# A change to a kernel

A Trainium2 kernel in raw Bass. Each change is traced through the code before it is run; then its result is given, and at the end why.

## The inputs

From the reference program:

~~~python
D_MODEL = 1024
BATCH = 1
SEQ = 512
DEPTH = 2
CHUNK = 64
HEAD_DIM = 64
ROPE_THETA = 10000.0
EPS = 1e-6
NEG_INF = -1e30
A_Q_HEADS = 8
A_KV_HEADS = 2
A_WINDOW = 128
A_WIN_CHUNKS = A_WINDOW // CHUNK
B_HEADS = 8
B_PREV_CHUNKS = 8
B_MAX_REL = 128
C_HEADS = 8
C_V_DIM = 2 * HEAD_DIM
Q_BLOCK = 128
A_Q = A_Q_HEADS * HEAD_DIM
A_KV = A_KV_HEADS * HEAD_DIM
A_W = A_Q
B_W = B_HEADS * HEAD_DIM
EVEN_IN = A_Q + 2 * A_KV + A_W + 4 * B_W
EVEN_MIX = A_W + B_W
C_QK = C_HEADS * 2 * HEAD_DIM
C_W = C_HEADS * C_V_DIM
ODD_IN = 2 * C_QK + 2 * C_W
N_EVEN = (DEPTH + 1) // 2
N_ODD = DEPTH // 2
EVEN_SIZES = (A_Q, A_KV, A_KV, A_W, B_W, B_W, B_W, B_W)
N_A_LAYERS = DEPTH // 2
N_B_LAYERS = DEPTH - N_A_LAYERS
DN_ALPHA = (2 * DEPTH) ** 0.25
DN_BETA = (8 * DEPTH) ** -0.25
SSD_EXPAND = 2
SSD_D_INNER = SSD_EXPAND * D_MODEL
SSD_HEAD_DIM = 64
SSD_N_HEADS = SSD_D_INNER // SSD_HEAD_DIM
SSD_N_GROUPS = 8
SSD_HEADS_PER_GROUP = SSD_N_HEADS // SSD_N_GROUPS
SSD_D_STATE = 128
def setup_inputs(seed=0):
    out = dict(first_inputs(seed))
    for name, value in second_inputs(seed + 1).items():
        if name != "x":
            out[name + "_2"] = value
    return out
def setup_inputs(seed=0):
    import zlib
    import numpy as np
    out = dict(_drawn_inputs(seed))
    spreads = {}
    factors = {'ev_norm': 8.0,
     'ev_a_q_norm': 8.0,
     'ev_a_k_norm': 8.0,
     'ev_a_sinks': 8.0,
     'ev_b_q_norm': 8.0,
     'ev_b_k_norm': 8.0,
     'od_norm': 3.398,
     'od_q_norm': 6.374,
     'od_k_norm': 6.62,
     'od_lambda_k1': 3.255,
     'od_lambda_k2': 5.13,
     'od_subln': 7.354,
     'ssd_conv_b_2': 50.256,
     'ssd_D_2': 27.32,
     'ssd_norm_g_2': 25.755,
     'kv_norm_g_2': 8.0,
     'kv_up_k_2': 2.795,
     'q_norm_g_2': 8.0,
     'ffn_conv_b_2': 6.657}
    for name, (base, spread) in spreads.items():
        noise = np.random.default_rng([zlib.crc32(name.encode()), seed]).standard_normal(out[name].shape)
        drawn = base * np.exp(spread * noise) if base else spread * noise
        out[name] = __import__('jax').numpy.asarray(drawn.astype(out[name].dtype))
    for name, factor in factors.items():
        out[name] = (out[name] * factor).astype(out[name].dtype)
    return out
~~~

## The kernel

This version passes the check below. Parts that the changes do not touch are left out, as marked.

~~~python
import math
from contextlib import ExitStack
from dataclasses import dataclass, field
import concourse.bass as bass
from concourse import mybir
import numpy as np
F32 = mybir.dt.float32
F32R = mybir.dt.float32r
I32 = mybir.dt.int32
ACT = mybir.ActivationFunctionType
ALU = mybir.AluOpType
AX = mybir.AxisListType
# ... lines 13 to 17 left out
NWR = 3
# ... lines 19 to 44 left out
def cols(ap, k, n=128):
    return ap[:, k * n:(k + 1) * n]
# ... lines 47 to 80 left out
        self.ap, self.freed, self.idle = ap, [], True
class Use:
    def __init__(self, slot):
        self.slot, self.ap, self.freed, self.ready = slot, slot.ap, slot.freed, []
        slot.freed, slot.idle = [], False
    def release(self, *ends):
        self.slot.freed, self.slot.idle = list(ends), True
class Ring:
    def __init__(self, slots):
        self.slots = slots
    def free(self, n=1):
        return sum(s.idle for s in self.slots) >= n
def ring(aps, freed=()):
    out = Ring([Slot(a) for a in aps])
    for s in out.slots:
        s.freed = list(freed)
# ... lines 97 to 108 left out
class Unit:
    bank: object
    done: tuple = None
# ... lines 112 to 125 left out
class Plan:
    def __init__(self, mem, T, weights):
        self.mem, self.T = mem, T
# ... lines 129 to 133 left out
        self.idle = {n: 0.0 for n in STEPS}
        self.ends = {}
        self.tasks = None
        self.slots = slots = [Slot(a) for a in mem["psum"]]
        self.pj, self.aux, self.sb = Ring(slots[0:2]), Ring([slots[2], slots[5]]), Ring(slots[3:5])
        self.at, self.ob = Ring(slots[3:6]), Ring(slots[6:8])
        self.pj3, self.ob3 = Ring(slots[0:3]), Ring(slots[5:8])
        self.tmp, self.long = ring(mem["tmp"]), ring(mem["long"])
# ... lines 142 to 181 left out
    def put(self, kind, *o):
        name = ENGINE[kind]
        self.steps[name].append((kind, o))
        self.place[kind].append(len(self.steps[name]))
        step = (kind, len(self.place[kind]))
        t = max(self.idle[name], self.ready(kind, o)) + self.length(kind, o)
        self.idle[name] = t - (OVERLAP if name in ("act", "dve") else 0)
        self.ends[step] = t + (PE_DEEP if name == "pe" else 0)
        return step
    def forward(self, task, got=None):
# ... lines 192 to 194 left out
    def start(self, rank, gen):
        task = Task(rank, gen)
        at = next((i for i, t in enumerate(self.tasks) if t.rank > rank), len(self.tasks))
        self.tasks.insert(at, task)
        try:
            self.forward(task)
        except StopIteration:
            self.tasks.remove(task)
    def run(self, *gens):
# ... lines 204 to 234 left out
    def at_once(self, gen):
        got = None
        while True:
            try:
                step = gen.send(got)
            except StopIteration as e:
                return e.value
            if callable(step):
                assert step()
                got = None
            else:
                got = self.put(*step)
    def take(self, ring):
        return Use(min((s for s in ring.slots if s.idle), key=lambda s: self.when(s.freed)))
    def taken(self, ring):
        while not ring.free():
            yield ring.free
        return self.take(ring)
# ... lines 253 to 260 left out
        over = [self.w[m - NSTAGE].hi, self.w[m - NSTAGE].lo] if m >= NSTAGE else []
        w.loaded = self.put(f"w_in{m % NSTAGE}", w, over)
    def next_split(self):
# ... lines 264 to 266 left out
        used = self.when(self.w[m - NWR].used) if m >= NWR else 0.0
# ... lines 268 to 274 left out
        over = [self.w[m - NWR].used] if m >= NWR else []
# ... lines 276 to 284 left out
    def weight(self, src, ahead=NWR):
        n = len(self.seen)
        self.seen.append(src)
        if len(self.weights) <= n:
            self.weights.append(src)
        if self.tasks is None:
            self.presplit(n + ahead)
        while self.nsplit <= n:
            yield lambda: self.nsplit > n
        return self.w[n]
    def proj(self, x, srcs):
        return self.at_once(self.proj_g(x, srcs))
    def proj_g(self, x, srcs):
        u = Unit((yield from self.taken(self.pj)))
        k0, total = 0, sum(s.shape[1] for s in srcs)
        for src in srcs:
            w = yield from self.weight(src)
            for k in range(src.shape[1]):
                kk = k0 + k
                while x.t[kk] is None:
                    yield lambda: x.t[kk] is not None
                u.done = w.used = yield ("mm", u, w, k, x, kk, kk == 0, kk == total - 1)
# ... lines 307 to 340 stand in the diff
            w = yield from self.weight(src)
            n = src.shape[2]
# ... lines 343 to 356 left out
    def rms(self, srcs, toks, gcol, n, eps, H, L, freed, bank=None):
# ... lines 358 to 370 left out
        out, xs, ends = [], [], []
# ... lines 372 to 398 left out
        out, kept, hi, ends = [], [], [], []
# ... lines 400 to 411 left out
    def halves_g(self, src, ready, dst, parts, freed=()):
        his, ends = [], []
# ... lines 414 to 417 left out
        dst.ready = ends
        return ends
    def split_q_g(self, src, ready, dst):
        h0, h1, l0, l1 = dst.ap
        up, down = slice(0, 64), slice(64, 128)
# ... lines 423 to 440 left out
        g.ready = [b]
# ... lines 442 to 457 left out
        dst.ready = [b3]
# ... lines 459 to 465 left out
        pt.ready = [(yield (on, pt, tb, t, 128 * n))]
# ... lines 467 to 470 left out
        self.P, self.res = P, P.mem["res"]
        self.tok, self.c, self.after = {}, {}, {}
    def center(self, k):
        P, x = self.P, self.res[:, k, :]
# ... lines 475 to 477 left out
        s.ready = [(yield ("csq", s, x, self.c[k]))]
        self.after[k] = list(s.ready)
# ... lines 480 to 501 left out
        bank.ready = [t]
    def add(self, k, tok):
        P, res = self.P, self.res
# ... lines 505 to 536 left out
class Splits:
    def __init__(self, P, freed):
        self.P, self.freed, self.t = P, freed, []
    def add(self, k, tok):
        mem = self.P.mem
        self.t.append((yield from self.P.split_g(mem["res"][:, k, :], mem["xh"][:, k, :], mem["xl"][:, k, :], [tok],
                                                 self.freed())))
class SquareStats:
    def __init__(self, P):
        self.P, self.acc = P, None
    def add(self, k, tok):
        P = self.P
        s = yield from P.taken(P.tmp)
        s.ready = [(yield ("sq", s, P.mem["res"][:, k, :], tok))]
        if self.acc is None:
            self.acc = s
        else:
            t = yield ("acc", self.acc.ap, s, self.acc.ready, s.ready)
            s.release(t)
            self.acc.ready = [t]
        if k == 7:
            self.bank = Use(P.at.slots[0])
# ... lines 559 to 565 stand in the diff
            while toks[k] is None:
                yield lambda: toks[k] is not None
            yield from stats.add(k, toks[k])
# ... lines 569 to 575 stand in the diff
    for j, u in enumerate(us):
        P.start(2, post(j, u))
    for j in range(wide, 8):
        u = yield from P.proj_g(y, srcs(j))
        P.start(2, post(j, u))
    return toks
# ... lines 582 to 587 left out
    expd: tuple = None
class Gates:
# ... lines 590 to 596 stand in the diff
    def bring(self, j, u):
        self.raw[j] = yield ("gate_in", self.sg[:, j, :], u, self.over)
        u.bank.release(self.raw[j])
        if j % 2:
            P = self.P
            P.put("table", "silu_and_others", [])
            for i in (j - 1, j):
                self.t[i] = P.put("gate_s", self.sg[:, i, :], self.raw[i])
            P.put("table", "natural_log_exp_and_others", [])
class Halves:
    def __init__(self, P, n):
        self.P, self.n, self.small = P, n, n <= 256
    def banks(self):
        P, n = self.P, self.n
        if self.small:
            self.uses = [(yield from P.taken(P.sb))]
            both = blocks(self.uses[0].ap, 256)
        else:
            while not P.sb.free(2):
                yield lambda: P.sb.free(2)
            self.uses = [Use(s) for s in P.sb.slots]
            both = P.mem["sb"]
        self.s = both[:, :, 0:n]
# ... lines 620 to 630 left out
def even_layer(P):
    mem, T = P.mem, P.T
# ... lines 633 to 636 left out
        P.zeroed = [P.put("zero", z) for z in (h0[64:128, :], h1[0:64, :], l0[64:128, :], l1[0:64, :])]
# ... lines 638 to 640 left out
    gates = Gates(P, mem["e_sg"], [])
# ... lines 642 to 652 left out
    got = {}
# ... lines 654 to 667 left out
        bank = yield from P.taken(P.aux)
# ... lines 669 to 676 left out
    def stream():
        yield from prep(0, 12, "a_kn", True, "k", ks)
        yield from prep(0, 8, "a_qn", True, "q", qs)
        u = yield from P.proj_g(x, [T["e_av"]])
        P.start(5, va_post(u))
        us = []
        for r in (P.at, P.at, P.at, P.ob):
            us.append(Unit((yield from P.taken(r))))
        yield from P.proj_tok_g(x, [T["e_bv"][j] for j in range(4)], us)
        for b in range(4):
            P.start(5, vb_post(b, us[b]))
        for fb in range(1, 8):
            if fb < 4:
                yield from prep(fb, 8 + fb, "a_qn", True, "q", qs)
# ... lines 691 to 700 stand in the diff
            t = yield ("sink_x", sx, mn.ap, negsink(fb), ends + [tneg])
            t = yield ("sink", sx.ap, t)
            t = yield ("sums", sm.ap, sx.ap, [t] + ends)
            sx.release(t)
            ends = ends + [t]
        t = yield ("rec", sm.ap, ends)
        o = yield from P.taken(P.tmp)
        t = yield ("o_n", o, ob, 64, sm.ap, ends + [t])
        mn.release(t)
        sm.release(t)
        f = yield ("feat", ob, o, t)
        o.release(f)
        while gates.t[fb] is None:
            yield lambda: gates.t[fb] is not None
        v = yield from P.taken(P.tmp)
        e = yield ("y_g", v, ob, None, gates.sg[:, fb, :], f, gates.t[fb])
        ob.release(e)
        yt[fb] = yield from P.split_g(v.ap, yH[:, fb, :], yL[:, fb, :], [e], [])
        v.release(yt[fb])
    def back(fb, i, kb0, halves, tiles, ob, mn, sm, ends):
        nb = halves.n // 128
        for hs in ([(0, 1)] if halves.small else [(0,), (1,)]):
            pt, t = yield from P.flip_g([cols(halves.p[hh], b) for hh in hs for b in range(nb)], nb * len(hs),
                                        [tiles[hh].expd for hh in hs], pts)
            if hs[-1]:
                for u in halves.p_uses:
                    u.release(t, *([] if halves.small else [t0]))
            t0 = t
            for at, hh in enumerate(hs):
                vs = [va[:, kb0 + b, hh * 64:hh * 64 + 64] if fb < 4 else
                      vb[:, kb0 + b, (2 * fb - 8 + hh) * 64:(2 * fb - 7 + hh) * 64] for b in range(nb)]
                t = yield ("pv", ob, (2 * i + hh) * 64, 64, [pt.ready, tv],
                           [cols(pt.ap, at * nb + b) for b in range(nb)], vs)
                ends.append(t)
            pt.release(t)
        if len(ends) == 16:
            P.start(2, finish(fb, ob, mn, sm, ends))
    def attend():
        while len(tv) < 5 or len(tb) < 8:
            yield lambda: len(tv) == 5 and len(tb) == 8
        for fb in range(8):
# ... lines 742 to 747 left out
            mn, sm = (yield from P.taken(rl)), (yield from P.taken(rl))
            ends = []
            for i in range(4):
# ... lines 751 to 758 left out
                                     [q.ready, k.ready, P.zeroed], n)))
                if i == 3:
# ... lines 761 to 766 stand in the diff
                        t = [(yield ("mask", g.s[64:128, :, 0:64], t))]
                else:
# ... lines 769 to 782 left out
                for u in g.uses:
                    u.release(*(a.expd for a in tiles))
# ... lines 785 to 791 stand in the diff
    mem, T = P.mem, P.T
    res, H, L = mem["res"], mem["xh"], mem["xl"]
# ... lines 794 to 796 left out
    gates = Gates(P, mem["o_sg"], over)
# ... lines 798 to 816 left out
    got = {}
    yt = [None] * 8
    freed = []
# ... lines 820 to 828 left out
    def stream():
        yield from prep(0, 8, "od_qn", "q", qs)
        yield from prep(0, 16, "od_kn", "k", ks)
        for half in range(2):
            us = []
            for r in (P.at, P.at, P.at, P.ob):
                us.append(Unit((yield from P.taken(r))))
            yield from P.proj_tok_g(x, [T["o_v"][half, j] for j in range(4)], us)
            for b in range(4):
                P.start(5, v_post(b, half, us[b]))
# ... lines 839 to 856 stand in the diff
        sm.release(t)
        mn.release(t)
# ... lines 859 to 866 left out
        z = yield from P.taken(P.tmp)
        e = yield ("y_g", z, ob, P.V("subln"), gates.sg[:, h, :], f, [gates.t[h], tsub])
# ... lines 869 to 875 stand in the diff
        t = yield ("pv", ob, i * 128, 128, [pt.ready, tv], [cols(pt.ap, b) for b in range(nb)],
# ... lines 877 to 884 stand in the diff
        for h in range(8):
            while len(got.get(h, ())) < 2:
                yield lambda: len(got.get(h, ())) == 2
            q, k = got[h]["q"], got[h]["k"]
# ... lines 889 to 895 stand in the diff
                yield from g.banks()
                t = []
# ... lines 898 to 900 left out
                                     [q.ready, k.ready, P.zeroed], n)))
# ... lines 902 to 907 stand in the diff
                ex = []
# ... lines 909 to 914 left out
                r = yield ("rec2", mn.ap[:, 2 * i:2 * i + 1], sm.ap[:, 2 * i + 1:2 * i + 2], ex)
                c = yield ("mix_c", mn.ap[:, 2 * i:2 * i + 1], sm.ap[:, 2 * i:2 * i + 1], lam, [r, tlam])
# ... lines 917 to 926 stand in the diff
class Group:
    xs: object
# ... lines 929 to 934 stand in the diff
    yH, yL = mem["sy_h"], mem["sy_l"]
    pj2, P.pj = P.pj, P.pj3
# ... lines 937 to 939 left out
    P.tmp = Ring(tmps.slots[0:2])
    old = [over] + [s.freed for s in spare]
    dt, dta, cum, wend = (mem["dts"][:, j, :, :] for j in range(4))
# ... lines 943 to 946 left out
    bank = P.take(P.pj)
# ... lines 948 to 958 left out
    dec = {}
    def decay():
        cb = yield from P.taken(P.pj)
        t = yield ("cumsum", cb, dta, tdta)
        dec["cum"] = yield ("cum_n", cum, cb, t)
        t2 = yield ("wend_a", wend, cb, cum, dec["cum"])
        cb.release(t2)
        t3 = yield ("wend_e", wend, t2)
        dec["wend"] = yield ("wend_m", wend, dt, t3)
    xr, zr = ring(mem["s_xbc"], old), ring(mem["s_z"], old)
# ... lines 969 to 971 left out
    got = {}
    yt = [None] * 16
    normed = []
    def conv(G, j, ch, u):
        v = G.xs.ap[:, j, :]
        t = yield ("conv0", v, u, P.V("cb", ch), P.V("cw", 3 * 32 + ch), G.xs.freed)
        for tap in (2, 1, 0):
            t = yield ("tap", v, u, P.V("cw", tap * 32 + ch), 3 - tap, t)
        u.bank.release(t)
        G.x_t[j] = t
# ... lines 982 to 996 stand in the diff
        cbm, st, us = ((yield from P.taken(one["s_cbm"])), (yield from P.taken(one["s_st"])),
# ... lines 998 to 1027 left out
        y2, ends, yb = [None] * 2, [], [None] * 2
        state = {"heads": 0}
        def head(hh):
# ... lines 1031 to 1053 left out
            if hh == 3:
# ... lines 1055 to 1057 left out
                us.release(t)
            if hh % 2:
# ... lines 1060 to 1072 stand in the diff
                yield lambda: len(normed) >= g - 1 and state["heads"] >= hh - 2
            P.start(1, head(hh))
        while state["heads"] < 4:
            yield lambda: state["heads"] == 4
    def norm(g, y2):
# ... lines 1078 to 1084 left out
        bank = yield from P.taken(P.at)
# ... lines 1086 to 1091 left out
        ends = []
        for j in range(2):
            yg = y2[j]
# ... lines 1095 to 1101 left out
    def scans():
        for g in range(8):
            while g not in got:
                yield lambda: g in got
            yield from scan(g)
    stats = LayerStats(P)
# ... lines 1108 to 1131 stand in the diff
    mem, T = P.mem, P.T
    res = mem["res"]
    aH, aL = mem["fa_h"], mem["fa_l"]
    P.put("table", "silu_and_others", [])
    at, halves = [None] * 22, {}
# ... lines 1137 to 1146 left out
        a.ready = [t]
# ... lines 1148 to 1153 left out
        at[j] = yield from P.split_g(a.ap, aH[:, j, :], aL[:, j, :], [t], over)
        a.release(at[j])
# ... lines 1156 to 1162 stand in the diff
                u = yield from P.proj_g(x, [T["f_up"][layer, c]])
                P.start(2, post(c, u))
# ... lines 1165 to 1171 stand in the diff
    P.run((8, stream()))
    P.put("table", "natural_log_exp_and_others", [])
# ... lines 1174 to 1201 left out
    P.rope_ready = [t1, t2]
def mla(P, x, kept, over):
    mem, T = P.mem, P.T
# ... lines 1205 to 1210 left out
        dst.ready = [t]
# ... lines 1212 to 1215 left out
        return P.rms([s.ap for s in us], [s.ready for s in us], lambda k: P.V(gname, k), len(us),
                     P.c(C_E6, 1), H, L, freed)
# ... lines 1218 to 1228 left out
    def values(half):
        us = []
# ... lines 1231 to 1234 left out
    us = P.at_once(values(0))
# ... lines 1236 to 1239 left out
    kr.freed = [over]
    qn, kn, qr, rl, pr, pts = (ring(mem[n], [over, x_read]) for n in ("m_qn", "m_kn", "m_qr", "small", "m_p", "m_pt"))
    got = {"q": {}, "k": {}, "r": {}}
    yt = [None] * 8
    up, down = slice(0, 64), slice(64, 128)
# ... lines 1245 to 1258 left out
        q.ready = [t]
# ... lines 1260 to 1263 left out
        c.ready = [(yield ("q_in", c, u, -scale))]
# ... lines 1265 to 1271 left out
    def stream():
        for h in range(8):
            if h % 2 == 0:
                u = yield from P.proj_g(cq, [T["m_qup"][8 + h // 2]])
                P.start(4, r_post(h, u))
            u = yield from P.proj_g(cq, [T["m_qup"][h]])
            P.start(4, q_post(h, u))
            u = yield from P.proj_g(ckv, [T["m_kup"][h]])
            P.start(4, k_post(h, u))
            if h == 0:
# ... lines 1282 to 1288 stand in the diff
        o = yield from P.taken(P.tmp)
        t = yield ("o_n", o, ob, 128, sm.ap[:, 0:4], to + [r])
        mn.release(t)
        sm.release(t)
        f = yield ("feat", ob, o, t)
        o.release(f)
        yt[h] = yield from P.split_g(ob.ap, yH[:, h, :], yL[:, h, :], [f], rotdone)
        ob.release(yt[h])
    def back(h, i, p, n, e, ob, mn, sm, to):
        nb = n // 128
        pt, t = yield from P.flip_g([cols(p.ap, b) for b in range(nb)], nb, e, pts)
        p.release(t)
        t = yield ("pv", ob, i * 128, 128, [pt.ready, tv], [cols(pt.ap, b) for b in range(nb)],
                   [v[:, b, h * 128:(h + 1) * 128] for b in range(nb)])
        pt.release(t)
        to.append(t)
        if len(to) == 4:
            P.start(2, finish(h, ob, mn, sm, to))
    def attend():
        for h in range(8):
# ... lines 1309 to 1314 left out
            mn, sm = (yield from P.taken(rl)), (yield from P.taken(rl))
            to = []
            for i in range(4):
# ... lines 1318 to 1322 left out
                if i == 3:
                    q.release(t)
# ... lines 1325 to 1330 stand in the diff
                e = yield ("exp", p.ap[:, 0:n], S, mn.ap[:, i:i + 1], sm.ap[:, i:i + 1], t, [p.freed, sm.freed], n)
                s.release(e)
                P.start(1, back(h, i, p, n, e, ob, mn, sm, to))
# ... lines 1334 to 1340 stand in the diff
    P = Plan(mem, T, weights)
    P.pload = [P.put("const_in"), P.put("vec_in"), P.put("bro_in")]
    P.xload = []
# ... lines 1344 to 1346 left out
    P.rope_ready = P.pload
    for m in range(min(NSTAGE, len(weights))):
        P.load(m)
        P.nload = m + 1
    P.lload = [P.put("lqk_in")]
    P.bload = [P.put("bias_in"), P.pload]
    rt, bank, over = even_layer(P)
    xt, over = odd_layer(P, rt, bank, over)
    st, over = ssd(P, xt, over)
    for layer in range(2):
# ... lines 1357 to 1360 left out
        st, over = ffn(P, layer, x, kept, over)
        if layer == 0:
            x, kept = P.layer_norm(st, lambda k: P.V("lfg", k), lambda k: P.V("lfb", k), mem["xh"], mem["xl"], over)
    _, kept = P.layer_norm(st, lambda k: P.V("lfg", 8 + k), lambda k: P.V("lfb", 8 + k), None, None, over)
# ... lines 1365 to 1369 left out
        self.e, self.P, self.S, self.seen = e, P, S, {}
# ... lines 1371 to 1382 left out
def pe_program(e, P, S):
    pe = Lane(e, P, S)
    ident, ones = P.c(C_ID), P.c(C_ONE)
    for kind, o in P.steps["pe"]:
        if kind == "mm":
# ... lines 1388 to 1396 left out
            e.matmul(u.bank.ap, lo, x.h[:, kk, :], start=False, stop=last).then_inc(S["mm"], 1)
# ... lines 1398 to 1433 left out
        elif kind == "flip":
            tb, parts, ready, n = o
# ... lines 1436 to 1448 left out
        elif kind == "feat":
            fb, ot, normed = o
# ... lines 1451 to 1476 left out
        elif kind == "bc_t":
            tb, X, ready = o
# ... lines 1479 to 1483 left out
        elif kind == "x_t":
            tb, X, j, ready = o
# ... lines 1486 to 1489 left out
            t.then_inc(S["x_t"], 1)
        elif kind == "cb":
            bank, X, ready = o
# ... lines 1493 to 1528 left out
def act_program(e, P, S):
# ... lines 1530 to 1533 left out
    for kind, o in P.steps["act"]:
# ... lines 1535 to 1563 left out
        elif kind == "gate":
            dst, u, freed = o
            act.wait_ge(u.done)
            act.wait_ge(freed)
            e.activation(dst, u.bank.ap, ACT.Silu).then_inc(S["gate"], 1)
        elif kind == "va_in":
            vf, u = o
            act.wait_ge(u.done)
            act.freed(vf)
            e.activation(vf.ap, u.bank.ap, ACT.Copy).then_inc(S["va_in"], 1)
        elif kind == "qsq":
            s, u = o
            act.wait_ge(u.done)
            act.freed(s)
            e.activation(s.ap, u.bank.ap, ACT.Square).then_inc(S["qsq"], 1)
        elif kind == "exp":
            p, s, least, total, ready, freed, n = o
            act.wait_ge(ready)
            act.wait_ge(freed)
            e.activation(p, s, ACT.Exp, bias=least, scale=-1.0, accum_out=total).then_inc(S["exp"], 1)
# ... lines 1584 to 1592 left out
        elif kind == "sub_sq":
# ... lines 1594 to 1597 left out
            e.activation(junk, src, ACT.Square, accum_out=out).then_inc(S["sub_sq"], 1)
        elif kind == "gate_in":
            dst, u, freed = o
            act.wait_ge(u.done)
# ... lines 1602 to 1611 left out
        elif kind == "conv0":
            v, u, bias, scale, freed = o
            act.wait_ge(u.done)
            act.wait_ge(freed)
            e.activation(v, u.bank.ap, ACT.Identity, bias=bias, scale=scale).then_inc(S["conv0"], 1)
        elif kind == "z_in":
            z, u, freed = o
            act.wait_ge(u.done)
            act.wait_ge(freed)
            e.activation(z, u.bank.ap, ACT.Copy).then_inc(S["z_in"], 1)
# ... lines 1622 to 1625 left out
        elif kind == "zsilu":
            z, ready = o
            act.wait_ge(ready)
            e.activation(z, z, ACT.Silu).then_inc(S["zsilu"], 1)
# ... lines 1630 to 1634 left out
        elif kind == "u_in":
            us, ub, c0, nch, ready, n = o
            act.wait_ge(ready)
            act.freed(us)
            e.activation(us.ap[:, c0 * 256:(c0 + nch) * 256], ub.ap[:, 0:nch * 256], ACT.Copy).then_inc(S["u_in"], 1)
# ... lines 1640 to 1649 left out
        elif kind == "dt_in":
            s1, u = o
            act.wait_ge(u.done)
# ... lines 1653 to 1670 left out
        elif kind == "wend_e":
            wend, ready = o
# ... lines 1673 to 1675 left out
        elif kind == "gsq":
            sq, yg, ready = o
            act.wait_ge(ready)
            act.freed(sq)
            e.activation(sq.ap, yg.ap, ACT.Square).then_inc(S["gsq"], 1)
# ... lines 1681 to 1718 left out
        elif kind == "f0":
            a, u, bias, scale = o
            act.wait_ge(u.done)
# ... lines 1722 to 1731 left out
        elif kind == "lat":
            dst, u, freed = o
            act.wait_ge(u.done)
# ... lines 1735 to 1741 left out
        elif kind == "q_in":
            q, u, scale = o
            act.wait_ge(u.done)
            act.freed(q)
            e.activation(q.ap, u.bank.ap, ACT.Copy, scale=scale).then_inc(S["q_in"], 1)
        elif kind == "v_a":
            dst, u, freed = o
            act.wait_ge(u.done)
            act.wait_ge(freed)
            e.activation(dst, u.bank.ap, ACT.Copy).then_inc(S["v_a"], 1)
def dve_program(e, P, S):
    dve = Lane(e, P, S)
    for kind, o in P.steps["dve"]:
# ... lines 1755 to 1764 left out
        elif kind == "v_in":
            dst, u, freed = o
            dve.wait_ge(u.done)
# ... lines 1768 to 1789 left out
        elif kind == "qk_n":
# ... lines 1791 to 1793 left out
            dve.wait_ge(u.done)
            dve.freed(dst)
            e.scalar_tensor_tensor(dst.ap, u.bank.ap, gain, r.ap, ALU.mult, ALU.mult).then_inc(S["qk_n"], 1)
        elif kind == "rope_s":
            x, rp, permuted, table = o
            dve.wait_ge(permuted)
            dve.wait_ge(table)
# ... lines 1801 to 1807 left out
        elif kind == "mask":
            s, scored = o
            dve.wait_ge(scored)
            e.memset(s, FAR).then_inc(S["mask"], 1)
        elif kind == "add_b":
            s, bias, scored, bias_ready, n = o
            dve.wait_ge(scored)
            dve.wait_ge(bias_ready)
            e.tensor_tensor(s, s, bias, ALU.add).then_inc(S["add_b"], 1)
        elif kind == "mn":
# ... lines 1818 to 1820 left out
            e.tensor_reduce(least, s, AX.X, ALU.min).then_inc(S["mn"], 1)
# ... lines 1822 to 1837 left out
        elif kind == "sums":
            sums, sinks, ready = o
            dve.wait_ge(ready)
            e.tensor_tensor(sums, sums, sinks, ALU.add).then_inc(S["sums"], 1)
        elif kind == "rec":
            sums, ready = o
            dve.wait_ge(ready)
            e.reciprocal(sums, sums).then_inc(S["rec"], 1)
# ... lines 1846 to 1860 left out
        elif kind == "res_add":
            res, u, ready = o
            dve.wait_ge(u.done)
# ... lines 1864 to 1874 left out
        elif kind == "lam_r":
            out, lq, ready = o
            dve.wait_ge(ready)
            e.tensor_reduce(out, lq, AX.X, ALU.add).then_inc(S["lam_r"], 1)
# ... lines 1879 to 1890 left out
        elif kind == "sub_e":
            out, total, eps, ready = o
            dve.wait_ge(ready)
            e.scalar_tensor_tensor(out, total, eps, total, ALU.mult, ALU.mult).then_inc(S["sub_e"], 1)
# ... lines 1895 to 1898 left out
        elif kind == "rec2":
            out, total, summed = o
            dve.wait_ge(summed)
            e.reciprocal(out, total).then_inc(S["rec2"], 1)
        elif kind == "mix_c":
            c, total, lam, inverted = o
            dve.wait_ge(inverted)
            e.scalar_tensor_tensor(c, total, c, lam[:, 3:4], ALU.mult, ALU.mult).then_inc(S["mix_c"], 1)
# ... lines 1907 to 1915 left out
        elif kind == "xs":
# ... lines 1917 to 1921 left out
            e.tensor_tensor(dst.ap[:, :, at * 64:(at + 1) * 64], src[:, :, hh, :],
                            scale.unsqueeze(2).to_broadcast([128, 4, 64]), ALU.mult).then_inc(S["xs"], 1)
# ... lines 1924 to 1929 left out
        elif kind == "seg":
# ... lines 1931 to 1934 left out
            e.tensor_scalar(cols(sg.ap, c), cols(bank.ap, c), cum, 0.0, ALU.add, ALU.min).then_inc(S["seg"], 1)
# ... lines 1936 to 1940 left out
        elif kind == "st0":
# ... lines 1942 to 1944 left out
            e.tensor_copy(st.ap[:, hh * 64:hh * 64 + 64], us.ap[:, hh * 64:hh * 64 + 64]).then_inc(S["st0"], 1)
        elif kind == "st":
# ... lines 1947 to 1950 left out
            e.scalar_tensor_tensor(st.ap[:, at(c)], st.ap[:, at(c - 1)], cc.ap[:, c * 128 + 127:c * 128 + 128],
                                   us.ap[:, at(c)], ALU.mult, ALU.add).then_inc(S["st"], 1)
        elif kind == "cc_m":
# ... lines 1954 to 1957 left out
            e.tensor_tensor(cc.ap, cc.ap, X[:, 3, :], ALU.mult).then_inc(S["cc_m"], 1)
        elif kind == "y_d":
# ... lines 1960 to 1963 left out
            e.scalar_tensor_tensor(yg.ap, x, skip, yb.ap, ALU.mult, ALU.add).then_inc(S["y_d"], 1)
# ... lines 1965 to 1968 left out
            e.tensor_tensor(yg.ap, yg.ap, z, ALU.mult).then_inc(S["y_z"], 1)
# ... lines 1970 to 2119 left out
    mem, T = P.mem, P.T
# ... lines 2121 to 2147 left out
        S = {kind: sem("s_" + kind) for kind in ENGINE if kind != "table"}
        mem = {}
        ps = ctx.enter_context(nc.psum_tensor("ps", [128, 8, 512], F32))
# ... lines 2151 to 2155 left out
        def at(name, off, shape, dt=F32):
# ... lines 2157 to 2217 left out
        for n, shape in (("s_xdt", [128, 4, 256]), ("s_xw", [128, 4, 256]), ("s_bt", [128, 384]),
                         ("s_st", [128, 768]), ("s_u", [128, 768])):
# ... lines 2220 to 2232 left out
        P = order(mem, T, order(mem, T, []).seen)
        P.out = out
# ... lines 2235 to 2282 left out
    e_out = i["ev_w_out"][0]
    e_out = cat([pair(e_out[0:512].T).T, e_out[512:1024]], 0)
# ... lines 2285 to 2330 left out
def kernel(**inputs):
# ... lines 2332 to 2335 left out
    T = {n: nc.dram_tensor("in_" + n, a.shape, mybir.dt.from_np(a.dtype), kind="ExternalInput").ap()
# ... lines 2337 to 2340 left out
    got = r.results[0]["out_0"]
    return got.transpose(1, 0, 2).reshape(1024, 512).T.reshape(1, 512, 1024)
~~~

## The check

Each version is built for the chip and then run in the instruction-level simulator with its race detector on. The run must end, and the outputs must be finite and agree with the reference within bounds. A version can fail by a data race, a semaphore race, a deadlock, NaN or inf, wrong values, a read of memory that it has not written, or a refusal by the build. The simulator fills memory that was never written with NaN and refuses most reads of bytes that still belong to an earlier tile.

## Change 1, to the kernel above

~~~diff
--- before.py
+++ after.py
@@ -307,34 +307,53 @@
             w.over = True
             k0 += src.shape[1]
         return u
-    def proj_wide_g(self, x, srcs):
-        us = []
-        for _ in srcs:
-            us.append(Unit((yield from self.taken(self.pj))))
-        total, k0 = sum(s.shape[1] for s in srcs[0]), 0
-        for part in range(len(srcs[0]) - 1):
-            for u, s in zip(us, srcs):
+    def proj_wide_g(self, x, srcs, banks=None):
+        banks = banks or (lambda: self.pj.slots)
+        parts, total = srcs[0][:-1], sum(s.shape[1] for s in srcs[0])
+        us, ws, at, k0 = [], [], [], 0
+        for part in range(len(parts)):
+            for i, s in enumerate(srcs):
+                if part == 0:
+                    us.append(Unit((yield from self.taken(Ring(banks())))))
                 w = yield from self.weight(s[part])
                 for k in range(k0, k0 + s[part].shape[1]):
                     while x.t[k] is None:
                         yield lambda: x.t[k] is not None
-                    u.done = w.used = yield ("mm", u, w, k - k0, x, k, k == 0, False)
+                    us[i].done = w.used = yield ("mm", us[i], w, k - k0, x, k, k == 0, False)
                 w.over = True
-            k0 += s[part].shape[1]
-        ws = []
-        for i, s in enumerate(srcs):
-            ws.append((yield from self.weight(s[-1], NWR - i)))
-        for k in range(k0, total):
+            k0 += parts[part].shape[1]
+        def due():
+            return next((i for i, k in enumerate(at) if k < total and x.t[k] is not None), None)
+        more = lambda: len(at) < len(us) or len(us) < len(srcs) and any(s.idle for s in banks())
+        while len(at) < len(srcs) or min(at) < total:
+            while due() is None and not more():
+                yield lambda: due() is not None or more()
+            i = due()
+            if i is None:
+                if len(at) == len(us):
+                    us.append(Unit(self.take(Ring(banks()))))
+                ws.append((yield from self.weight(srcs[len(at)][-1])))
+                at.append(k0)
+                continue
+            us[i].done = ws[i].used = yield ("mm", us[i], ws[i], at[i] - k0, x, at[i], at[i] == 0, at[i] == total - 1)
+            at[i] += 1
+            ws[i].over = at[i] == total
+        return us
+    def first_two(self, x, srcs, done):
+        for j, u in enumerate(self.at_once(self.proj_pair_g(x, srcs))):
+            done(j, u)
+    def proj_pair_g(self, x, srcs):
+        us = [Unit((yield from self.taken(self.pj))), Unit((yield from self.taken(self.pj)))]
+        ws = [(yield from self.weight(srcs[0])), (yield from self.weight(srcs[1], NWR - 1))]
+        n = srcs[0].shape[1]
+        for k in range(n):
             while x.t[k] is None:
                 yield lambda: x.t[k] is not None
             for w, u in zip(ws, us):
-                u.done = w.used = yield ("mm", u, w, k - k0, x, k, k == 0, k == total - 1)
+                u.done = w.used = yield ("mm", u, w, k, x, k, k == 0, k == n - 1)
         for w in ws:
             w.over = True
         return us
-    def first_two(self, x, srcs, done):
-        for j, u in enumerate(self.at_once(self.proj_wide_g(x, [[s] for s in srcs]))):
-            done(j, u)
     def proj_tok_g(self, x, srcs, us):
         k0, total = 0, sum(s.shape[1] for s in srcs)
         for src in srcs:
@@ -559,7 +578,7 @@
             t = yield ("ones", self.bank, self.acc, self.acc.ready, True, True)
             self.acc.release(t)
             self.bank.ready = [t]
-def outputs(P, y, srcs, evac, stats, wide=2, begin=None):
+def outputs(P, y, srcs, evac, stats, third=lambda: [], wide=3, begin=None):
     toks = [None] * 8
     def follow():
         for k in range(8):
@@ -569,7 +588,7 @@
     def post(j, u):
         toks[j] = yield evac(j, u)
         u.bank.release(toks[j])
-    us = yield from P.proj_wide_g(y, [srcs(j) for j in range(wide)])
+    us = yield from P.proj_wide_g(y, [srcs(j) for j in range(wide)], lambda: P.pj.slots + third())
     if begin is not None:
         begin()
     P.start(3, follow())
@@ -590,7 +609,7 @@
     def __init__(self, P, sg, over):
         self.P, self.sg, self.over = P, sg, over
         self.raw, self.t = {}, [None] * 8
-        self.beside = {3: 4, 4: 5, 6: 6, 7: 7}
+        self.beside = {4: [4], 5: [5], 7: [6, 7]}
     def first(self, j, u):
         self.t[j] = self.P.put("gate", self.sg[:, j, :], u, self.over)
         u.bank.release(self.t[j])
@@ -691,10 +710,10 @@
             else:
                 yield from prep(fb, 9 + fb, "b_qn", False, "q", qs)
                 yield from prep(fb, 13 + fb, "b_kn", False, "k", ks)
-            if fb in gates.beside:
-                u = yield from P.proj_g(x, [w[gates.beside[fb]]])
-                P.start(5, gates.bring(gates.beside[fb], u))
-        rt.append((yield from outputs(P, y, lambda j: [T["e_out"][j]], evac, sums)))
+            for j in gates.beside.get(fb, ()):
+                u = yield from P.proj_g(x, [w[j]])
+                P.start(5, gates.bring(j, u))
+        rt.append((yield from outputs(P, y, lambda j: [T["e_out"][j]], evac, sums, third)))
     def finish(fb, ob, mn, sm, ends):
         if fb < 4:
             sx = yield from P.taken(rl)
@@ -761,6 +780,8 @@
                     q.release(*t)
                 if i == 3 and fb > 2:
                     k.release(*t)
+                if i == 3 and fb == 7:
+                    scored.append(t)
                 if fb < 4:
                     t = [(yield ("mask", g.s[0:64, :, n - 64:n], t))]
                     if i > 0:
@@ -785,7 +806,8 @@
                 P.start(1, back(fb, i, kb0, g, tiles, ob, mn, sm, ends))
     y = Acts(yH, yL, yt)
     evac = lambda j, u: ("res_add", res[:, j, :], u, xt[j])
-    sums, rt = SquareStats(P), []
+    sums, rt, scored = SquareStats(P), [], []
+    third = lambda: P.sb.slots[1:2] if scored else []
     P.run((1, attend()), (6, bias()), (8, stream()))
     return rt[0], sums.bank, P.fence()
 def odd_layer(P, rt, bank, over):
@@ -839,18 +861,12 @@
         for h in range(1, 8):
             yield from prep(h, 8 + h, "od_qn", "q", qs)
             u = yield from prep(h, 16 + h, "od_kn", "k", ks)
-            if h in gates.beside:
-                u = yield from P.proj_g(x, [w[gates.beside[h]]])
-                P.start(5, gates.bring(gates.beside[h], u))
+            for j in gates.beside.get(h, ()):
+                u = yield from P.proj_g(x, [w[j]])
+                P.start(5, gates.bring(j, u))
         freed.append(u.done)
-        yield from outputs(P, y, lambda j: [T["o_out"][j]], evac, parts)
-    def finish(h, ob, mn, sm, rr, to):
-        ends = []
-        j = yield from P.taken(P.tmp)
-        for i in range(4):
-            ends.append((yield ("sub_sq", cols(j.ap, i), ob.ap[:, i * 128:(i + 1) * 128], rr.ap[:, i:i + 1], to,
-                                rr.freed, j.freed)))
-        j.release(*ends)
+        yield from outputs(P, y, lambda j: [T["o_out"][j]], evac, parts, third)
+    def finish(h, ob, mn, sm, rr, to, ends):
         s1 = sm.ap.rearrange("p (i a) -> p i a", a=2)[:, :, 0]
         t = yield ("sub_e", rr.ap[:, 4:8], s1, 128 * 1e-6, ends)
         t = yield ("sub_a", rr.ap[:, 4:8], rr.ap[:, 0:4], t)
@@ -869,7 +885,7 @@
         ob.release(e)
         yt[h] = yield from P.split_g(z.ap, yH[:, h, :], yL[:, h, :], [e], over)
         z.release(yt[h])
-    def back(h, i, g, ready, ob, mn, sm, rr, to):
+    def back(h, i, g, ready, ob, mn, sm, rr, to, ends):
         nb = i + 1
         pt, t = yield from P.flip_g([cols(g.p[0], b) for b in range(nb)], nb, ready, pts)
         g.p_uses[0].release(t)
@@ -877,8 +893,12 @@
                    [v[:, b, h * 128:(h + 1) * 128] for b in range(nb)])
         pt.release(t)
         to.append(t)
-        if len(to) == 4:
-            P.start(2, finish(h, ob, mn, sm, rr, to))
+        j = yield from P.taken(P.tmp)
+        ends.append((yield ("sub_sq", j.ap[:, 0:128], ob.ap[:, i * 128:(i + 1) * 128], rr.ap[:, i:i + 1], t, rr.freed,
+                            j.freed)))
+        j.release(ends[-1])
+        if len(ends) == 4:
+            P.start(2, finish(h, ob, mn, sm, rr, to, ends))
     def attend():
         while len(tv) < 8:
             yield lambda: len(tv) == 8
@@ -889,7 +909,7 @@
             kh, kl = k.ap
             ob = yield from P.taken(P.ob)
             mn, sm, rr = (yield from P.taken(rl)), (yield from P.taken(rl)), (yield from P.taken(rs))
-            to = []
+            to, ends = [], []
             for i in range(4):
                 n = (i + 1) * 128
                 g = Halves(P, n)
@@ -902,6 +922,8 @@
                 if i == 3:
                     q.release(*t)
                     k.release(*t)
+                if i == 3 and h == 7:
+                    scored.append(t)
                 t = yield ("mask", g.s[0:64, :, n - 64:n], t)
                 t = yield ("mn", mn.ap[:, 2 * i:2 * i + 2], g.s, t, mn.freed, 2 * n)
                 yield from g.probs(pr)
@@ -917,10 +939,11 @@
                 d = yield ("mix_d", g.p[0], g.p[1], mn.ap[:, 2 * i:2 * i + 1], [c] + ex, n)
                 if not g.small:
                     g.p_uses[1].release(d)
-                P.start(1, back(h, i, g, d, ob, mn, sm, rr, to))
+                P.start(1, back(h, i, g, d, ob, mn, sm, rr, to, ends))
     y = Acts(yH, yL, yt)
     evac = lambda j, u: ("res_add", res[:, j, :], u, rt[j])
-    parts = Splits(P, lambda: freed)
+    parts, scored = Splits(P, lambda: freed), []
+    third = lambda: P.sb.slots[1:2] if scored else []
     P.run((1, attend()), (8, stream()))
     return parts.t, P.fence()
 @dataclass
@@ -929,6 +952,7 @@
     z: object
     x_t: list
     z_t: list
+    gate_t: list
 def ssd(P, xt, over):
     mem, T = P.mem, P.T
     res, H, L = mem["res"], mem["xh"], mem["xl"]
@@ -982,15 +1006,24 @@
     def z_in(G, j, u):
         G.z_t[j] = yield ("z_in", G.z.ap[:, j, :], u, G.z.freed)
         u.bank.release(G.z_t[j])
+    def zsilu(G):
+        G.gate_t += [P.put("zsilu", G.z.ap[:, j, :], G.z_t[j]) for j in range(2)]
+    def last_gates():
+        while 7 not in got or None in got[7].z_t:
+            yield lambda: 7 in got and None not in got[7].z_t
+        P.put("table", "silu_and_others", [])
+        zsilu(got[7])
+        P.put("table", "natural_log_exp_and_others", [])
     def scan(g):
         G = got[g]
-        xs, z, X = G.xs, G.z, G.xs.ap
-        while None in G.x_t + G.z_t or "wend" not in dec:
-            yield lambda: None not in G.x_t + G.z_t and "wend" in dec
+        xs, X = G.xs, G.xs.ap
+        while None in G.x_t or "wend" not in dec or (g and None in got[g - 1].z_t):
+            yield lambda: None not in G.x_t and "wend" in dec and not (g and None in got[g - 1].z_t)
         tc, tw = dec["cum"], dec["wend"]
         P.put("table", "silu_and_others", [])
         x_t = [P.put("xsilu", X[:, j, :], G.x_t[j]) for j in (2, 3, 0, 1)]
-        z_t = [P.put("zsilu", z.ap[:, j, :], G.z_t[j]) for j in range(2)]
+        if g:
+            zsilu(got[g - 1])
         P.put("table", "natural_log_exp_and_others", [])
         bt, xdt, xw = ((yield from P.taken(one["s_bt"])), (yield from P.taken(one["s_xdt"])),
                        (yield from P.taken(one["s_xw"])))
@@ -1060,13 +1093,16 @@
                 yg = yield from P.taken(P.long)
                 e = yield ("y_d", yg, X[:, j, :], P.V("D", 2 * g + j), yb[j], t, x_t)
                 yb[j].release(e)
-                e = yield ("y_z", yg, z.ap[:, j, :], e, z_t)
+                ends.append(e)
+                if j:
+                    xs.release(*ends)
+                while len(G.gate_t) < 2:
+                    yield lambda: len(G.gate_t) == 2
+                e = yield ("y_z", yg, G.z.ap[:, j, :], e, G.gate_t)
                 yg.ready = [e]
-                ends.append(e)
                 y2[j] = yg
-                if len(ends) == 2:
-                    z.release(*ends)
-                    xs.release(*ends)
+                if None not in y2:
+                    G.z.release(y2[0].ready, y2[1].ready)
                     P.start(3, norm(g, y2))
         for hh in range(4):
             while len(normed) < g - 1 or state["heads"] < hh - 2:
@@ -1108,24 +1144,26 @@
     x8 = []
     evac = lambda j, u: ("res_al", res[:, j, :], u, x8[j])
     def stream():
-        for g in range(8):
-            while not (xr.free() and zr.free()):
-                yield lambda: xr.free() and zr.free()
-            G = got[g] = Group(P.take(xr), P.take(zr), [None] * 4, [None] * 2)
-            for j, ch in ((2, 16 + g), (3, 24 + g), (0, 2 * g), (1, 2 * g + 1)):
-                u = yield from P.proj_g(x, [T["s_xbc"][ch]])
-                P.start(4, conv(G, j, ch, u))
-            for j in range(2):
-                u = yield from P.proj_g(x, [T["s_z"][2 * g + j]])
-                P.start(5, z_in(G, j, u))
-        yield from outputs(P, y, lambda j: [T["s_out"][j][:, 0:8], T["s_out"][j][:, 8:16]], evac, stats, 3, begin)
+        for g in range(9):
+            if g < 8:
+                xs = yield from P.taken(xr)
+                got[g] = Group(xs, None, [None] * 4, [None] * 2, [])
+                for j, ch in ((2, 16 + g), (3, 24 + g), (0, 2 * g), (1, 2 * g + 1)):
+                    u = yield from P.proj_g(x, [T["s_xbc"][ch]])
+                    P.start(4, conv(got[g], j, ch, u))
+            if g:
+                got[g - 1].z = yield from P.taken(zr)
+                for j in range(2):
+                    u = yield from P.proj_g(x, [T["s_z"][2 * g - 2 + j]])
+                    P.start(5, z_in(got[g - 1], j, u))
+        yield from outputs(P, y, lambda j: [T["s_out"][j][:, 0:8], T["s_out"][j][:, 8:16]], evac, stats, begin=begin)
     def begin():
         fin = P.fence()
         for s in spare:
             s.freed, s.idle = list(fin), True
         P.tmp = tmps
         x8.extend(P.put("x8", res[:, i, :], L[:, i, :], H[:, i, :], fin) for i in range(8))
-    P.run((1, scans()), (2, decay()), (8, stream()))
+    P.run((1, scans()), (2, decay()), (3, last_gates()), (8, stream()))
     P.pj = pj2
     return stats, P.fence()
 def ffn(P, layer, x, kept, over):
@@ -1156,7 +1194,7 @@
     def stream():
         for j in range(22):
             if j == 0:
-                for c, u in zip((0, 22), (yield from P.proj_wide_g(x, [[T["f_up"][layer, c]] for c in (0, 22)]))):
+                for c, u in zip((0, 22), (yield from P.proj_pair_g(x, [T["f_up"][layer, c] for c in (0, 22)]))):
                     P.start(2, post(c, u))
                 continue
             for c in (j, 22 + j):
@@ -1165,7 +1203,7 @@
             if j == 6 and layer == 0:
                 P.start(6, rotation(P))
         down = lambda j: [T["f_dn"][layer, j][:, k:min(k + 8, 22)] for k in (0, 8, 16)]
-        yield from outputs(P, y, down, evac, stats)
+        yield from outputs(P, y, down, evac, stats, wide=1)
     y = Acts(aH, aL, at)
     stats = LayerStats(P)
     evac = lambda j, u: ("res_al", res[:, j, :], u, [kept[j], x.t[j]])
@@ -1282,7 +1320,7 @@
                 us = yield from values(1)
                 for b in range(4):
                     P.start(4, v_post(b, 1, us[b]))
-        yield from outputs(P, y, lambda j: [T["m_out"][j]], evac, stats)
+        yield from outputs(P, y, lambda j: [T["m_out"][j]], evac, stats, third)
     caus = P.c(C_CAUS)
     def finish(h, ob, mn, sm, to):
         r = yield ("rec", sm.ap[:, 0:4], to)
@@ -1325,6 +1363,8 @@
                     k.release(t)
                 if i == 3 and h % 2:
                     r.release(t)
+                if i == 3 and h == 7:
+                    scored.append(t)
                 t = yield ("add_b", S[:, n - 128:n], caus, t, [], 128)
                 t = yield ("mn", mn.ap[:, i:i + 1], S, t, mn.freed, n)
                 p = yield from P.taken(pr)
@@ -1334,7 +1374,8 @@
     rotdone = [over, ckv.t, cq.t]
     y = Acts(yH, yL, yt)
     evac = lambda j, u: ("res_al", res[:, j, :], u, [kept[j], x.t[j]])
-    stats = LayerStats(P)
+    stats, scored = LayerStats(P), []
+    third = lambda: P.sb.slots[1:2] if scored else []
     P.run((1, attend()), (3, k_turn()), (8, stream()))
     return stats, P.fence()
 def order(mem, T, weights):
~~~

### Trace

1. The hunks, in order.
- `proj_wide_g`: takes PSUM banks from `banks()`, opens units as banks come free; new `proj_pair_g` holds the old lockstep form on `pj`.
- `outputs`: new `third`, `wide=3`; banks are `P.pj.slots + third()`.
- `Gates.beside`: gates 4, 5, 6, 7 move to heads 4, 5, 7, 7.
- Even `stream`: loops over `beside`, passes `third`.
- Even `attend`: `scored.append(t)` at `i == 3, fb == 7`; `third` is `P.sb.slots[1:2]`, bank 4.
- Odd `stream`, `finish`, `back`, `attend`: `sub_sq` moves from `finish` into `back`, waits on `t` in place of `to`; touches bank `ob` (6 or 7), `rr`, `tmp`, `S["sub_sq"]`, `S["pv"]`.
- `Group.gate_t`, `zsilu`, `last_gates`, `scan`: `zsilu` of group g-1 moves into `scan(g)`.
- `head`: `xs` and `z` released separately; `y_z` waits on `gate_t`.
- SSD `stream`: z projections lag one group; ring `zr` taken later.
- `ffn`: `proj_pair_g`, `wide=1`.
- `mla`: `scored`, `third`.

2. `proj_wide_g`, one part (even layer, 8 chunks, assuming `y` has 8). `parts` is empty, `k0 = 0`, `total = 8`. With `at = []`, `due()` is None; `more()` holds once bank 0 or 1 is idle, so unit 0 takes a bank, weight n, `at = [0]`. While `y.t[k]` is None, unit 1 takes the other bank. Unit 2 needs an idle slot in `banks()`; banks 0 and 1 are released only by `post`, after the return, so it needs bank 4 through `third()`. Does bank 4 arrive? `scored` fills at the last head, `u.release(*(a.expd for a in tiles))` frees it, and `attend` does not depend on `outputs`. Flags: `at[i] == 0` first, `at[i] == 7` last, one group per bank. Three weights are live against `NWR = 3`, which fits; the split loop is mostly left out.

3. Is bank 4 safe to borrow? `scored.append(t)` follows `g.banks()` of the last trip (n = 512 in the odd layer, `Use(s) for s in P.sb.slots`), so the slot is not idle until its release, and `Use` carries `slot.freed` to the `mm`. The wait lines of `mm` are left out. `SquareStats` and `LayerStats` are started after the return; `SquareStats` uses `P.at.slots[0]`, bank 3, not 4. In `mla` the take of `s` is left out; `take` selects only `s.idle` slots, which covers it.

4. Several parts. SSD: `parts` has one entry, three units taken in `part == 0` from `pj3` (banks 0, 1, 2), `k0 = 8`, `total = 16`; `len(at) < len(us)` loads the three last weights, and `at` runs 8 to 15 with last at 15. FFN with `wide=1`: parts 8 and 8, `k0 = 16`, `total = 22`, `at[i] - k0` runs 0 to 5. `outputs` then covers `range(1, 8)`. Every chunk is accumulated once. `proj_pair_g` equals the old one-part code with `NWR` and `NWR - 1`.

5. Gates. `bring(j)` applies `gate_s` to j-1 and j at odd j, reading `self.raw[j - 1]`. Order 4, 5, 6, 7 is kept; `bring(6)` is started at rank 5 before the eight-chunk projection of gate 7. `finish(4)` needs `gates.t[4]`, now set after `prep(5)`; `finish(6)` after `prep(7)`. Could `prep(7)` wait on `finish(6)`? q and k slots are released in `attend` at `i == 3`, not in `finish`. `finish(4)` holds one `ob` and one `tmp`, and `attend(5)` has the other `ob`. The ring sizes are left out; the printed lines show no cycle.

6. Odd `sub_sq`, before. It waited on `to`, all four `pv` steps of the head, since `finish` started at `len(to) == 4`. All TensorE writes of `pv` into `ob` had ended before ScalarE read the bank.

7. Odd `sub_sq`, after. `ob = yield from P.taken(P.ob)` is taken once per head, one bank of 512 fp32 (`ps` is `[128, 8, 512]`). For h = 0, in bank 6 or 7:
- i = 0: `pv` writes columns 0:128; `sub_sq` reads 0:128, waiting on that `t`, `rr.freed`, `j.freed`.
- i = 1: `("pv", ob, 128, 128, [pt.ready, tv], ...)` writes 128:256.
- i = 2 writes 256:384, i = 3 writes 384:512.
All use 128 query partitions, so every quadrant of the same bank. The Trainium skill, "PSUM — Partial Sum Buffer", states that two engines on one bank and quadrant collide even at disjoint columns, ScalarE reading against a TensorE write included.

8. Does anything order `pv(1)` after `sub_sq(0)`? Its ready list is `pt.ready` and `tv`; `ob.freed` comes from an earlier use of the bank. `pt.ready` is the copy out of `flip`, which waits on `mix_d(1)`, which waits on `exp(1)`. A chain exists only if TensorE has waited, directly or through another engine, for `sub_sq(0)` or for a ScalarE step that sits behind it in the queue and implies its completion. `attend` (rank 1, started first) goes on to i = 1 as soon as `back(0)` is started, and `exp(1)` needs scores, `mask`, `mn` and a `pr` slot, while `sub_sq(0)` needs `flip`, the copy, `pv` and a `tmp` slot. So `exp(1)` can be placed ahead of `sub_sq(0)`. The engine of the `pt` copy is the variable `on`, chosen in lines left out. Even behind `sub_sq(0)` on ScalarE, its increment is on another semaphore; no printed wait names `S["sub_sq"]` for a `pv`. The `ends` tokens reach only `j.release` and steps of `finish`. The same gap holds for i = 1 against 2 and i = 2 against 3, in eight heads: 24 pairs, none closed by a line.

9. The rest of that hunk. `rr.ap[:, i]` is written by `accum_out` and `sub_e` waits on `ends`; `sub_a` follows it. `len(ends) == 4` implies all four `pv` were put. The junk `j.ap[:, 0:128]` waits on `j.freed` and is released with `ends[-1]`. These hold.

10. SSD. `z_in(got[g - 1])` reads `G.z.freed` after `got[g - 1].z` is set. `scan(g)` waits for z of g-1, projected right after the convolutions of g. `zr` is freed by `y_z` of an older group, which needs `gate_t` from the scan after it. With g = 1: z(0) taken, `scan(1)` gates it, `y_z(0)` frees it; `scans` must leave `scan(0)` first, through `state["heads"] == 4`, whose increment is left out. If it follows `y_z`, the plan stalls; the printed lines do not decide it. `xs.release(*ends)` at `j == 1` covers both `y_d` only if head 1 put its `y_d` first; heads up to two apart overlap, so this is possible but unshown. `last_gates` brackets `zsilu` with both table puts, without a yield between.

11. Weighing. Steps 2 to 5 and 9 close on printed lines. Step 10 leaves two questions on unseen lines, and the data race there would come later in the run. Step 8 is shown by the printed code: a ScalarE read of bank `ob` and a later TensorE write to the same bank with no wait between them, repeated per head in the odd layer. The forecast is a data race, as a PSUM bank conflict between `sub_sq` and the next `pv`.

Verdict before the run: it fails with a data race (chance of passing: 20 in 100).

### Result

The version failed with a data race.

~~~text
PsumBankConflict: PSUM bank conflict (core 0): PE WRITE(ps) and the earlier Activation READ(ps) both use PSUM bank 6, partitions 0-31, and nothing orders them: the earlier instruction is Activation instruction #478 and engine PE is only synchronized with Activation instructions through #477.
Prior Instruction I-11290 : ACT Activation wait:S[s_pv]>=93 out=[dt.float32@tmp6_87_set:[[512, 128], [1, 128]], dt.float32@r81_74_set:[[8, 128], [1, 1]]] in=[dt.float32@ps_set+3072:[[4096, 128], [1, 128]], 0, 1, 0] func=ActivationFunctionType.Square  update:S[s_sub_sq]++1
Current Instruction I-3113 :  PE Matmult wait:S[s_flip_d]>=40 out=[dt.float32@ps_set+3200:[[4096, 128], [1, 128]]] in=[dt.float32@o_v_120_set+896:[[4096, 128], [1, 128]], dt.float32@o_pt2_115_set:[[512, 128], [1, 128]]] start_tensor_calc=True stop_tensor_calc=False tile_size=(128, 128) tile_position=(0, 0) 
~~~

## Trying a fix

Step 8 found this. Activation #478, `sub_sq`, waits `s_pv` >= 93 and reads bank 6 at 3072; the PE `pv` writes 3200 there, waiting only `s_flip_d` >= 40. Each `pv` must be put after the previous block's `sub_sq` and carry its token.

~~~diff
--- before.py
+++ after.py
@@ -888,7 +888,9 @@
     def back(h, i, g, ready, ob, mn, sm, rr, to, ends):
         nb = i + 1
+        while len(ends) < i:
+            yield lambda: len(ends) >= i
         pt, t = yield from P.flip_g([cols(g.p[0], b) for b in range(nb)], nb, ready, pts)
         g.p_uses[0].release(t)
-        t = yield ("pv", ob, i * 128, 128, [pt.ready, tv], [cols(pt.ap, b) for b in range(nb)],
+        t = yield ("pv", ob, i * 128, 128, [pt.ready, tv] + ends, [cols(pt.ap, b) for b in range(nb)],
                    [v[:, b, h * 128:(h + 1) * 128] for b in range(nb)])
         pt.release(t)
~~~

Block i starts only after i `sub_sq` steps are put, so `pv` waits on all of them and no later `pv` can slip in before the next read. The sum `[pt.ready, tv] + ends` is a copy, so no later token enters the wait. The wait holds no `pt` slot, though it keeps a `g.p` slot longer. The changed order could stall the plan, and the open SSD questions of step 10 may have been hidden; these keep the odds moderate. Chance of passing: 70 in 100.

The patched version passed the check.

The run confirms the cure in the simulator; the patched version was not run on a chip. Change 1 is kept, with `sub_sq` still in `back`. The loop stands before `flip_g`, so the flip is held too; directly before the `pv` it would give the same order, but each block would then hold a `pt` slot while it waits, and that placement was not run. The lines of `pe_program` that turn the list of a `pv` into waits are left out, so that `+ ends` adds those waits rests on this run. The cause's "waiting only" fits the wait printed on I-3113; the step's list is `[pt.ready, tv]`. No run tested the loop and `+ ends` apart.

## Why change 1 failed

The rule is that of the Trainium skill, "PSUM — Partial Sum Buffer": two engines must not use one bank and quadrant at once, even at disjoint columns. Before the change, `if len(to) == 4` and the wait on `to` protected the bank, since no `pv` of the head remained after the first read. On a chip, an overlap would raise `PSUM_COLLISION`, status 1004, with wrong data for the reader (not run here).

The trace in hindsight. Step 8 decided it, on the columns of step 7; the message names i = 0 against i = 1 of head 7, since `o_v` is read at offset 896 = 7 × 128. Step 8's count of 24 open pairs, 3 in each of 8 heads, is not borne out: the run stopped at one pair, in the last head, and shows nothing of the two pairs after it. The wait `s_pv` >= 93 counts 64 `pv` steps of the even layer, 28 of heads 0 to 6 and the first of head 7, so the 21 pairs of heads 0 to 6 came earlier and raised nothing.

Step 8's remark that a step behind `sub_sq(0)` on ScalarE would not help, as it increments another semaphore, does not fit the message. The message counts Activation instructions in order, so a wait reaching past #477 would have covered the read. A pair is open only where the chain to `pv` ends ahead of `sub_sq`. The `pt` copy left open in step 8 signals `s_flip_d`, likely VectorE.

Step 11 was wrong to say that steps 2 to 5 close on printed lines: steps 2 and 3, like 5 and 10, rested partly on left-out lines. The patched version keeps those hunks unchanged and passed, so the stall at `state["heads"] == 4` does not occur there, and the early `xs.release(*ends)` and the borrowed bank 4 raised nothing in the simulator. Step 5 counts one `tmp` as held by `finish(4)`, but in the even layer `o.release(f)` stands before the wait on `gates.t[fb]`, so only `ob` is held there; its conclusion does not change.

To carry over. When a ScalarE or VectorE access to a PSUM bank is moved earlier so that it waits only on the matmuls of its own columns, check that every later access by another engine to the same bank and quadrant is ordered after it, by a wait on it or through a chain of waits. Disjoint columns give no protection.
